# A change to a kernel

A Trainium2 kernel in Tile. Each change is traced through the code before it is run; then its result is given, and at the end why.

## The inputs

From the reference program:

~~~python
D_MODEL = 1024
BATCH = 1
SEQ = 1024
DEPTH = 2
DEC_BATCH = 8
DEC_SEQ = 8
PAST_LEN = 2048
PAGE_SIZE = 128
N_HEADS = 8
HEAD_DIM = 64
ROT_DIM = HEAD_DIM // 4
ROPE_THETA = 500000.0
CONV_WIDTH = 3
D_FF = -(-8 * D_MODEL // (3 * 256)) * 256
Q_BLOCK = 128
LN_EPS = 1e-5
SUBLN_EPS = 1e-5
ALPHA = (2 * DEPTH) ** 0.25
BETA = (8 * DEPTH) ** -0.25
SCALE = HEAD_DIM ** -0.5
ATTN_LAYER = 1
kernel_name = "hybrid_shortconv_diffattn_decoder_step"
_drawn_inputs = setup_inputs
def setup_inputs(seed: int = 0) -> dict:
    key = jax.random.key(seed)
    ks = jax.random.split(key, 24)
    D, F, f32 = D_MODEL, D_FF, jnp.float32
    n_pages = PAST_LEN // PAGE_SIZE
    n_used = DEC_BATCH * n_pages
    n_pool = n_used + max(1, n_used // 4)
    nrm = lambda k, shp: jax.random.normal(k, shp, f32)
    page_table = jax.random.permutation(ks[5], n_pool)[:n_used].astype(jnp.int32).reshape(DEC_BATCH, n_pages)
    return {
        "x_prompt": nrm(ks[0], (BATCH, SEQ, D)),
        "x_sample": nrm(ks[1], (DEC_BATCH, DEC_SEQ, D)),
        "state_conv": nrm(ks[2], (DEC_BATCH, CONV_WIDTH - 1, D)),
        "cache_k": nrm(ks[3], (n_pool, PAGE_SIZE, 2 * N_HEADS, HEAD_DIM)),
        "cache_v": nrm(ks[4], (n_pool, PAGE_SIZE, N_HEADS, 2 * HEAD_DIM)),
        "page_table": page_table,
        "w_conv_in": nrm(ks[6], (D, 3 * D)) * D ** -0.5,
        "w_conv": nrm(ks[7], (CONV_WIDTH, D)) * CONV_WIDTH ** -0.5,
        "w_conv_out": nrm(ks[8], (D, D)) * (D ** -0.5 * BETA),
        "w_qkv": nrm(ks[9], (D, 3 * D)) * D ** -0.5,
        "lambda_q1": nrm(ks[10], (HEAD_DIM,)) * 0.1,
        "lambda_k1": nrm(ks[11], (HEAD_DIM,)) * 0.1,
        "lambda_q2": nrm(ks[12], (HEAD_DIM,)) * 0.1,
        "lambda_k2": nrm(ks[13], (HEAD_DIM,)) * 0.1,
        "subln_g": 1.0 + 0.02 * nrm(ks[14], (2 * HEAD_DIM,)),
        "w_attn_out": nrm(ks[15], (D, D)) * (D ** -0.5 * BETA),
        "ln_mix_g": 1.0 + 0.02 * nrm(ks[16], (DEPTH, D)),
        "ln_mix_b": 0.02 * nrm(ks[17], (DEPTH, D)),
        "w_ffn_in": nrm(ks[18], (DEPTH, D, 2 * F)) * D ** -0.5,
        "w_ffn_out": nrm(ks[19], (DEPTH, F, D)) * (F ** -0.5 * BETA),
        "ln_ffn_g": 1.0 + 0.02 * nrm(ks[20], (DEPTH, D)),
        "ln_ffn_b": 0.02 * nrm(ks[21], (DEPTH, D)),
    }
def setup_inputs(seed=0):
    import zlib
    import numpy as np
    out = dict(_drawn_inputs(seed))
    spreads = {}
    factors = {'lambda_q1': 8.0, 'lambda_q2': 3.509, 'subln_g': 8.0}
    for name, (base, spread) in spreads.items():
        noise = np.random.default_rng([zlib.crc32(name.encode()), seed]).standard_normal(out[name].shape)
        drawn = base * np.exp(spread * noise) if base else spread * noise
        out[name] = __import__('jax').numpy.asarray(drawn.astype(out[name].dtype))
    for name, factor in factors.items():
        out[name] = (out[name] * factor).astype(out[name].dtype)
    return out
~~~

## The kernel

This version passes the check below. Parts that the changes do not touch are left out, as marked.

~~~python
import math
from contextlib import ExitStack
from itertools import chain, cycle
import concourse.bass as bass
import concourse.tile as tile
from concourse import mybir
from concourse._compat import with_exitstack
F32 = mybir.dt.float32
F32R = mybir.dt.float32r
BF16 = mybir.dt.bfloat16
I32 = mybir.dt.int32
AF = mybir.ActivationFunctionType
ALU = mybir.AluOpType
AX = mybir.AxisListType
PSUM = bass.MemoryType.PSUM
P = 128
D = 1024
KT = D // P
NS = 64
NP = 1024
NT = NS + NP
CH = ((0, 364), (364, 362), (726, 362))
TT = (0,) + tuple(NS + P * i for i in range(NP // P))
F = 2816
FT = F // P
NSEQ = 8
DS = 8
NPAGE = 16
NH = 8
NPOOL = 160
SK = NPAGE * P
ALPHA = 4.0 ** 0.25
SCALE = 0.125
EPS = 1e-5
LAM_INIT = 0.8 - 0.6 * math.exp(-0.3)
class Ring:
    def __init__(self, *pools):
        self.pools = cycle(pools)
    def tile(self, *args, **kw):
        return next(self.pools).tile(*args, **kw)
@with_exitstack
def decoder_kernel(ctx: ExitStack, tc: tile.TileContext, i_: dict, o_: dict):
    nc = tc.nc
    PE, ACT, DVE, POOL, SP = nc.tensor, nc.scalar, nc.vector, nc.gpsimd, nc.sync
    cst = ctx.enter_context(tc.tile_pool(name="cst", bufs=1))
    rawp = ctx.enter_context(tc.tile_pool(name="rawp", bufs=3))
    wsp = ctx.enter_context(tc.tile_pool(name="wsp", bufs=9))
    sml = ctx.enter_context(tc.tile_pool(name="sml", bufs=4))
    drp = ctx.enter_context(tc.tile_pool(name="drp", bufs=1, space=bass.MemoryType.DRAM))
    ident = cst.tile([P, P], F32, name="ident")
    xTh = cst.tile([P, KT, NT], F32R, name="xTh")
    xTl = cst.tile([P, KT, NT], F32R, name="xTl")
    mhalf = cst.tile([P, 1], F32, name="mhalf")
    POOL.memset(mhalf, -0.5)
    q_dram = drp.tile([NP, D], F32, name="q_dram")
    x2_dram = drp.tile([NP, D], F32, name="x2_dram")
    s2_dram = drp.tile([P, 512], F32, name="s2_dram")
    pairs = cst.tile([P, P], F32, name="pairs")
    def fv(ap):
        return ap.bitcast(F32)
    def split_to(hi, lo, src, eng=None):
        ACT.copy(hi, src)
        (eng or DVE).tensor_tensor(lo, src, fv(hi), op=ALU.subtract)
    def load_split(src, width=D, eng=None, sub=None, lo_raw=False):
        raw = rawp.tile([P, width], F32, name="raw", tag="raw")
        (eng or SP).dma_start(raw, src)
        hi = wsp.tile([P, width], F32R, name="whi", tag="w")
        lp, tag = (rawp, "raw") if lo_raw else (wsp, "w")
        lo = lp.tile([P, width], F32R, name="wlo", tag=tag)
        split_to(hi, lo, raw, sub)
        return hi, lo, raw
    def passes(ah, al, bh, bl):
        return ((ah, bh), (ah, bl), (al, bh))
    def rstd_of(src, scale, bias):
        t = sml.tile([P, 1], F32, name="rs_t", tag="rs_t")
        n = src.shape[0]
        POOL.tensor_scalar(t[:n], src, scale, bias, op0=ALU.mult, op1=ALU.add)
        r = sml.tile([P, 1], F32, name="rs_r", tag="rs_r")
        POOL.tensor_tensor(r[:n], t[:n], mhalf[:n], op=ALU.pow)
        return r
    def in_type(pin, src, consume, chunks=CH):
        wh, wl, _ = src if isinstance(src, tuple) else load_split(src)
        for c0, cw in chunks:
            ps = pin.tile([P, 512], F32, name="pin", tag="pin")
            for k in range(KT):
                for n, (a, b) in enumerate(passes(wh, wl, xTh, xTl)):
                    PE.matmul(
                        ps[:, :cw], a[:, k * P:(k + 1) * P], b[:, k, c0:c0 + cw],
                        start=(k == 0 and n == 0), stop=(k == KT - 1 and n == 2),
                    )
            consume(c0, cw, ps[:, :cw])
    def residual(a, ps, first, s):
        if first or s is not None:
            kw = {} if s is None else {"accum_out": s}
            DVE.scalar_tensor_tensor(a, a, ALPHA if first else 1.0, ps, op0=ALU.mult, op1=ALU.add, **kw)
        else:
            DVE.tensor_tensor(a, a, ps, op=ALU.add)
    def out_type(pout, st, acts, wts, first, ln=None, at=0):
        last = len(acts) - 1
        def sample():
            ss = sml.tile([P, 1], F32, name="lsms", tag="lsms", bufs=2) if ln else None
            ps = pout.tile([P, 512], F32, name="pouts", tag="pout")
            for j, ((_, _, hs), (_, _, raw)) in enumerate(zip(acts, wts)):
                for half in range(2):
                    PE.matmul(ps[half * NS:half * NS + NS, :], hs, raw[:, half * 512:half * 512 + 512],
                              start=(j == 0), stop=(j == last), skip_group_check=True)
            residual(st["s"], ps, first, ss)
            return ln_sample(pout, st, ss, ln) if ln else iter(())
        for t in range(8):
# ... lines 110 to 112 left out
            s = sml.tile([P, 2], F32, name="lsm", tag="lsm") if ln else None
            for hf in range(2):
                ps = pout.tile([P, 512], F32, name="pout", tag="pout")
# ... lines 116 to 129 left out
    def ln_prompt(st, t, s, ln):
        x = st[t]
        g, b = ln["gb"]
        nmu = sml.tile([P, 1], F32, name="nmu", tag="nmu")
        DVE.tensor_scalar(nmu, s[:, 0:1], s[:, 1:2], -1.0 / D, op0=ALU.add, op1=ALU.mult)
        junk = ln["pool"].tile([P, D], F32, name="junk", tag="gb", bufs=1)
        ss = sml.tile([P, 1], F32, name="lss", tag="lss")
# ... lines 137 to 149 left out
    def ln_sample(pout, st, s, ln):
        x = st["s"]
        gb = rawp.tile([P, 2, 512], F32, name="gbf", tag="raw")
# ... lines 153 to 158 left out
        ps = pout.tile([P, 1], F32, name="pln", tag="pout")
        PE.matmul(ps, pairs, s, start=True, stop=True)
        nmu = sml.tile([P, 1], F32, name="nmus", tag="nmus", bufs=2)
        DVE.tensor_scalar(nmu, ps, -1.0 / D, None, op0=ALU.mult)
        junk = ln["pool"].tile([P, D], F32, name="junk", tag="gb", bufs=1)
        ss = sml.tile([P, 1], F32, name="lsss", tag="lsss", bufs=2)
        ACT.activation(junk[:, :512], x, AF.Square, bias=nmu[:, 0:1], accum_out=ss)
        yield
        ps = pout.tile([P, 1], F32, name="pln", tag="pout")
        PE.matmul(ps, pairs, ss, start=True, stop=True)
        t = sml.tile([P, 1], F32, name="lts", tag="lts", bufs=2)
# ... lines 170 to 177 left out
        if ln["turn"]:
            ps = pout.tile([P, 4, 2, NS], F32, name="ptrs", tag="pout")
# ... lines 180 to 186 left out
    def to_xT(pout, x, t):
        cs = slice(NS + t * P, NS + t * P + P)
        for j in range(2):
            ps = pout.tile([P, 4, P], F32, name="ptr", tag="pout")
            for k in range(4):
                PE.transpose(ps[:, k, :], x[:, (4 * j + k) * P:(4 * j + k + 1) * P], ident)
            hi = xTh[:, 4 * j:4 * j + 4, cs]
            ACT.copy(hi, ps)
            DVE.tensor_tensor(xTl[:, 4 * j:4 * j + 4, cs], ps, fv(hi), op=ALU.subtract)
    def stream(pool, tag):
        st = {t: pool.tile([P, D], F32, name=f"{tag}{t}", tag=f"{tag}{t}") for t in range(8)}
        st["s"] = pool.tile([P, 512], F32, name=f"{tag}s", tag=f"{tag}s")
        return st
    def fold_load(dst, rows):
        for half in range(2):
            SP.dma_start(dst[half * NS:half * NS + NS, :], rows[:, half * 512:half * 512 + 512])
    def fold_store(rows, src):
        for half in range(2):
            SP.dma_start(rows[:, half * 512:half * 512 + 512], src[half * NS:half * NS + NS, :])
    def load_gb(pool, n):
        g = pool.tile([P, D], F32, name="lng", tag="lng")
        b = pool.tile([P, D], F32, name="lnb", tag="lnb")
        SP.dma_start(g, i_["ln_g"][n:n + 1, :].partition_broadcast(P))
        SP.dma_start(b, i_["ln_b"][n:n + 1, :].partition_broadcast(P))
        return g, b
    xsT = cst.tile([P, KT, NS], F32, name="xsT")
    with tc.tile_pool(name="accp", bufs=1) as accp, \
         ExitStack() as conv_stack, \
         tc.tile_pool(name="pout0", bufs=4, space=PSUM) as pout, \
         tc.tile_pool(name="pin0", bufs=4, space=PSUM) as pin:
        hp = conv_stack.enter_context(tc.tile_pool(name="hp", bufs=6, reuse_waits="tile"))
        tp = conv_stack.enter_context(tc.tile_pool(name="tp", bufs=1, reuse_waits="tile"))
        st = stream(accp, "acc")
        taps = accp.tile([P, KT, 3], F32, name="taps")
        stT = accp.tile([P, KT, NSEQ, 2], F32, name="stT")
        cpT = accp.tile([P, KT, 2], F32, name="cpT")
        csT = accp.tile([P, KT, NSEQ, 2], F32, name="csT")
        w1 = [rawp.tile([P, D], F32, name="raw", tag="raw"),
              wsp.tile([P, D], F32R, name="whi", tag="w"), wsp.tile([P, D], F32R, name="wlo", tag="w")]
        def first_half(n):
            cs = slice(n * 512, n * 512 + 512)
            ACT.dma_start(w1[0][:, cs], i_["wci"][1][:, cs])
            split_to(w1[1][:, cs], w1[2][:, cs], w1[0][:, cs])
        first = {1: (w1[1], w1[2], None)}
        off = 0
        for ci, (c0, cw) in enumerate(CH):
            for j in range(KT // 2):
                xr = hp.tile([P, 2, cw], F32, name="xr", tag="h")
                SP.dma_start(xr, i_["xT"][:, off:off + 2 * cw].rearrange("p (k t) -> p k t", k=2))
                off += 2 * cw
                if ci == 0 and j % 2 == 0:
                    first_half(j // 2)
                split_to(xTh[:, 2 * j:2 * j + 2, c0:c0 + cw], xTl[:, 2 * j:2 * j + 2, c0:c0 + cw], xr)
            if ci < 2:
                first[2 - 2 * ci] = load_split(i_["wci"][2 - 2 * ci])
        SP.dma_start(ident, i_["ident"])
        SP.dma_start(pairs, i_["pairs"])
        SP.dma_start(taps, i_["taps"])
        SP.dma_start(stT, i_["stT"])
        def conv_feature(f):
            gb = tp.tile([P, NT], F32, name="gb", tag="gb", bufs=1)
            gc = tp.tile([P, NT], F32, name="gc", tag="gc", bufs=1)
            u = tp.tile([P, 80 + 2 + NP], F32, name="u", tag="u", bufs=1)
# ... lines 250 to 252 left out
            def put_gb(c0, cw, ps):
                ACT.copy(gb[:, c0:c0 + cw], ps)
            def put_gc(c0, cw, ps):
                ACT.copy(gc[:, c0:c0 + cw], ps)
            def put_u(c0, cw, ps):
                s = 0
                if c0 == 0:
                    DVE.tensor_tensor(
                        us[:, :, 2:], ps[:, 0:NS].rearrange("p (q s) -> p q s", s=DS),
                        gc[:, 0:NS].rearrange("p (q s) -> p q s", s=DS), op=ALU.mult)
                    s = NS
                DVE.tensor_tensor(
                    u[:, 82 + c0 + s - NS:82 + c0 + cw - NS], ps[:, s:], gc[:, c0 + s:c0 + cw], op=ALU.mult)
            puts = ((1, put_gc), (2, put_u), (0, put_gb))
            for chunk in CH if f == 0 else (None,):
                for m, put in puts:
                    in_type(pin, first[m] if f == 0 else i_["wci"][3 * f + m], put, (chunk,) if chunk else CH)
            POOL.tensor_copy(cpT[:, f, :], u[:, 80 + NP:82 + NP])
            POOL.tensor_copy(csT[:, f, :, :], us[:, :, DS:])
            z = gc
            zs = z[:, 0:NS].rearrange("p (q s) -> p q s", s=DS)
            for a in range(3):
# ... lines 275 to 277 left out
                if a == 0:
                    DVE.tensor_scalar(zs, sa, tap, None, op0=ALU.mult)
                    DVE.tensor_scalar(z[:, NS:], pa, tap, None, op0=ALU.mult)
                else:
                    DVE.scalar_tensor_tensor(zs, sa, tap, zs, op0=ALU.mult, op1=ALU.add)
                    DVE.scalar_tensor_tensor(z[:, NS:], pa, tap, z[:, NS:], op0=ALU.mult, op1=ALU.add)
            DVE.tensor_tensor(z, z, gb, op=ALU.mult)
            zh = hp.tile([P, NT], F32R, name="zh", tag="h")
            zl = hp.tile([P, NT], F32R, name="zl", tag="h")
            split_to(zh, zl, z)
            zf = hp.tile([P, NS], F32, name="zf", tag="hs", bufs=5)
            POOL.tensor_copy(zf, z[:, 0:NS])
            return zh, zl, zf
        def run_chunks(pout, st, sizes, feat, wout, ln, early=None):
# ... lines 292 to 294 left out
            for f in range(n):
                pend.append((f, feat(f)))
                if f == 1 and early is not None:
                    early()
                if f == n - 1 or len(pend) == sizes[0] + 1 and len(sizes) > 1:
                    m = sizes.pop(0)
                    now, pend = pend[:m], pend[m:]
                    wts = [load_split(wout[q]) for q, _ in now]
                    out_type(pout, st, [h for _, h in now], wts, now[0][0] == 0, ln if f == n - 1 else None)
        def load_x():
            fold_load(st["s"], i_["xn"][0:NS, :])
            for t in range(8):
                SP.dma_start(st[t], i_["xn"][NS + t * P:NS + t * P + P, :])
        def norm(n, pool, gpool, turn, keep=None, keeps=lambda x: None):
            return {"n": n, "gb": load_gb(gpool, n), "pool": pool, "turn": turn, "keep": keep, "keeps": keeps}
        run_chunks(pout, st, (2, 2, 1, 3), conv_feature, i_["wco"], norm(0, tp, accp, True), load_x)
        POOL.dma_start(o_["conv_p"], cpT)
        POOL.dma_start(o_["conv_s"], csT)
        def ffn(layer, pin, pout, hp, tp, st, ln):
            def feature(f):
                sg = tp.tile([P, NT], F32, name="sg", tag="gb", bufs=1)
                hh = hp.tile([P, NT], F32R, name="hh", tag="h")
                hl = hp.tile([P, NT], F32R, name="hl", tag="h")
                hs = hp.tile([P, NS], F32, name="hs", tag="hs", bufs=5)
                def put_g(c0, cw, ps):
                    ACT.activation(sg[:, c0:c0 + cw], ps, AF.Silu)
                def put_u(c0, cw, ps):
                    cs = slice(c0, c0 + cw)
                    hf = tp.tile([P, 364], F32, name="hf", tag="hf")
                    DVE.tensor_tensor(hf[:, :cw], ps, sg[:, cs], op=ALU.mult)
                    split_to(hh[:, cs], hl[:, cs], hf[:, :cw])
                    if c0 == 0:
                        POOL.tensor_copy(hs, hf[:, 0:NS])
                in_type(pin, i_["wfi"][layer, 2 * f], put_g)
                in_type(pin, i_["wfi"][layer, 2 * f + 1], put_u)
                return hh, hl, hs
            run_chunks(pout, st, (2,) * 9 + (4,), feature, i_["wfo"][layer], ln)
        conv_stack.close()
        with tc.tile_pool(name="hf0", bufs=8, reuse_waits="tile") as hp, \
             tc.tile_pool(name="tf0", bufs=2, reuse_waits="tile") as tp:
            ffn(0, pin, pout, hp, tp, st,
                norm(1, tp, accp, "f32", x2_dram, lambda x: SP.dma_start(s2_dram, x)))
    with tc.tile_pool(name="kvp", bufs=1, reuse_waits="tile") as kvp, \
         tc.tile_pool(name="ap", bufs=1, reuse_waits="tile") as ap, \
         tc.tile_pool(name="ap2", bufs=2, reuse_waits="tile") as ap2, \
         tc.tile_pool(name="psb", bufs=2, space=PSUM) as psb, \
         tc.tile_pool(name="pss", bufs=1, space=PSUM) as pss, \
         tc.tile_pool(name="pso", bufs=1, space=PSUM) as pso, \
         tc.tile_pool(name="ps2", bufs=2, space=PSUM) as ps2, \
         tc.manual_schedule(engines={mybir.EngineType.SP}):
        kv_slot = cycle(range(6))
        def kv_tile(name, shape, dtype=F32):
            return kvp.tile(shape, dtype, name=name, tag=f"kv{next(kv_slot)}")
        w0 = [load_split(i_["wqkv"][0, kh].rearrange("p k c -> p (k c)"), eng=POOL, lo_raw=kh == 0) for kh in range(2)]
        idb = ap2.tile([P, P], BF16, name="idb", bufs=1)
        cmask = ap2.tile([P, P], BF16, name="cmask", bufs=1)
        smask = ap.tile([P, 120], F32, name="smask")
        sel = ap.tile([P, 4], F32, name="sel")
        cmb = ap.tile([P, NS], F32, name="cmb")
        ropp = ap2.tile([P, 2, 8, 16], F32, name="ropp", bufs=1)
        rops = ap.tile([P, 2, 16], F32, name="rops")
        gs = ap2.tile([P, 1], F32, name="gs", bufs=1)
        lam6 = ap2.tile([P, 6, 64], F32, name="lam6", tag="pr", bufs=4)
        lamt = lam6[:, 0:4, :]
        ptab = ap.tile([1, NSEQ * NPAGE], I32, name="ptab")
        nlam = ap2.tile([P, 1], F32, name="nlam", bufs=1)
        lsum = ap.tile([P, 2], F32, name="lsum")
        lex = ap.tile([P, 2], F32, name="lex")
        lpr = lam6[:, 4:6, :]
        ccA = ap.tile([P, 2], F32, name="ccA")
        def constants():
            for tl, nm in ((idb, "idb"), (cmask, "cmask"), (smask, "smask"), (sel, "sel"), (cmb, "cmb"),
                           (ropp, "ropp"), (rops, "rops"), (ptab, "ptab")):
                SP.dma_start(tl, i_[nm])
            SP.dma_start(gs, i_["subg"])
            SP.dma_start(lamt, i_["lam"].partition_broadcast(P))
            DVE.tensor_scalar(gs, gs, 1.0 - LAM_INIT, None, op0=ALU.mult)
            DVE.tensor_tensor(lpr, lamt[:, 0:4:2, :], lamt[:, 1:4:2, :], op=ALU.mult)
            DVE.tensor_reduce(lsum, lpr, axis=AX.X, op=ALU.add)
            ACT.activation(lex, lsum, AF.Exp)
            DVE.tensor_tensor(nlam, lex[:, 1:2], lex[:, 0:1], op=ALU.subtract)
            DVE.tensor_scalar(nlam, nlam, LAM_INIT, None, op0=ALU.subtract)
            DVE.scalar_tensor_tensor(ccA, sel[:, 2:4], nlam[:, 0:1], sel[:, 0:2], op0=ALU.mult, op1=ALU.add)
        def rope(dst, cos, sin):
            n = dst.shape[1]
            x12 = dst[..., 0:16]
            ta = ap2.tile([P, 8, 16], F32, name="ropa", tag="ropa", bufs=1)
            tb = ap2.tile([P, 8, 16], F32, name="ropb", tag="ropb", bufs=1)
            va, vb = ta[:, :n, :], tb[:, :n, :]
            DVE.tensor_tensor(va, x12, cos, op=ALU.mult)
            DVE.tensor_tensor(vb[..., 0:8], dst[..., 8:16], sin[..., 0:8], op=ALU.mult)
            DVE.tensor_tensor(vb[..., 8:16], dst[..., 0:8], sin[..., 8:16], op=ALU.mult)
            DVE.tensor_tensor(x12, va, vb, op=ALU.add)
        vs = ap.tile([P, 512], F32, name="vs")
        qT = ap.tile([P, 4, P], F32, name="qT")
        kTs = ap.tile([P, 4, P], F32, name="kTs")
        qpads = [ap.tile([P, NH, 32], F32, name=f"qpad{n}", tag=f"qpad{n}") for n in range(2)]
        for qp in qpads:
            POOL.memset(qp, 0.0)
        def turn_qk(ty, nat):
            ps = pss.tile([P, 4, P], F32, name="pst", tag="ps")
            for j in range(4):
                PE.transpose(ps[:, j, :], nat[:, j * P:(j + 1) * P], ident)
            ACT.activation((qT, kTs)[ty], ps, AF.Copy, scale=(SCALE, 1.0)[ty])
        def sample_projections():
            pend = None
            for ty in range(3):
                psq = pso.tile([P, 512], F32, name="psq", tag="po")
                for pr in range(2):
                    for kh in range(2):
                        raws = []
                        for half in range(2):
                            raw = kv_tile("raws", [P, 4, 256])
                            SP.dma_start(raw, i_["wqkv"][3 * (2 * half + pr) + ty, kh])
                            raws.append(raw)
                        for k in range(4):
                            for half in range(2):
                                PE.matmul(
                                    psq[half * NS:half * NS + NS, pr * 256:pr * 256 + 256],
                                    xsT[:, 4 * kh + k, :], raws[half][:, k, :],
                                    start=(kh == 0 and k == 0), stop=(kh == 1 and k == 3),
                                    skip_group_check=True)
                        if pend is not None:
                            turn_qk(*pend)
# ... lines 419 to 421 left out
                nat = vs if ty == 2 else ap2.tile([P, 512], F32, name="snat", tag="pr", bufs=4)
# ... lines 423 to 432 left out
        def sample_attention():
            regs = {}
            def page(name, seq, p):
                if (seq, p) not in regs:
                    g4 = 4 * (p // 4)
                    base = seq * NPAGE + g4
                    _, rs = nc.values_load_multi_w_load_instructions(
                        ptab[0:1, base:base + 4], engines=[mybir.EngineType.SP],
                        min_val=0, max_val=NPOOL - 1)
                    for n in range(4):
                        regs[(seq, g4 + n)] = rs[n]
                r = regs.pop((seq, p))
                t = kv_tile(f"{name}pg", [P, NH, P])
                src = i_["ck" if name == "k" else "cv"]
                SP.dma_start(t.rearrange("p h d -> p (h d)"),
                             src[bass.ds(r, 1)].rearrange("a p f -> (a p) f"))
                return t
            def prep(seq):
                qp = qpads[seq % 2]
                q5 = qT.rearrange("p j (f q s) -> p j f q s", f=2, q=NSEQ)
                for j in range(4):
                    for c in range(2):
                        cp = slice(c * 64, c * 64 + 64)
                        o0 = (j % 2) * 16 + c * 8
                        POOL.tensor_copy(qp[cp, j:j + 5:4, o0:o0 + 8], q5[cp, j, :, seq, :])
                S = ap.tile([P, SK + NS], F32, name="S", tag="S", bufs=1)
                mx = sml.tile([P, 5], F32, name="smx", tag="smx", bufs=2)
                return qp, S, mx
            def keys(st, seq, g4, n, ps):
                qp, S, mx = st
                kp = page("k", seq, 4 * g4 + n)
                for h2 in range(2):
                    for t in range(4):
                        PE.matmul(ps[32 * t:32 * t + 32, n, :], qp[:, 2 * t + h2, :], kp[:, 2 * t + h2, :],
                                  start=(h2 == 0), stop=(h2 == 1), skip_group_check=True)
                if n == 3:
                    DVE.tensor_reduce(mx[:, g4:g4 + 1], ps, axis=AX.XY, op=ALU.max)
                    ACT.copy(S[:, g4 * 512:g4 * 512 + 512], ps.rearrange("p a b -> p (a b)"))
            def fresh(st, seq):
                qp, S, mx = st
                ps = psb.tile([P, 512], F32, name="psN", tag="pb")
                for h2 in range(2):
                    for t in range(4):
                        h = 2 * t + h2
                        PE.matmul(ps[32 * t:32 * t + 32, 0:NS], qp[:, h, :],
                                  kTs[:, h % 4, (h // 4) * NS:(h // 4) * NS + NS],
                                  start=(h2 == 0), stop=(h2 == 1), skip_group_check=True)
                DVE.tensor_tensor(S[:, SK:], ps[:, 0:NS], smask[:, 56 - 8 * seq:120 - 8 * seq], op=ALU.add)
                DVE.tensor_reduce(mx[:, 4:5], S[:, SK:], axis=AX.X, op=ALU.max)
            def softmax(st, seq):
                qp, S, mx = st
                nm = sml.tile([P, 1], F32, name="snm", tag="snm", bufs=2)
                DVE.tensor_reduce(nm, mx, axis=AX.X, op=ALU.max, negate=True)
                l5 = sml.tile([P, 5], F32, name="sl5", tag="sl5", bufs=2)
                for g4 in range(5):
                    Sg = S[:, g4 * 512:min(g4 * 512 + 512, SK + NS)]
                    ACT.activation(Sg, Sg, AF.Exp, bias=nm[:, 0:1], accum_out=l5[:, g4:g4 + 1])
                    if g4 == 1 or g4 == 3:
                        yield
                l = sml.tile([P, 1], F32, name="sl", tag="sl", bufs=2)
                DVE.tensor_reduce(l, l5, axis=AX.X, op=ALU.add)
                rl = sml.tile([P, 1], F32, name="srl", tag="srl", bufs=2)
                DVE.reciprocal(rl, l)
                cf = sml.tile([P, 2], F32, name="scf", tag="scf", bufs=2)
                DVE.tensor_scalar(cf, ccA, rl[:, 0:1], None, op0=ALU.mult)
                PT = ap.tile([P, NPAGE, P], F32, name="PT", tag="PT", bufs=1)
                PN = ap.tile([P, P], F32, name="PN", tag="PN", bufs=1)
                S2 = ap2.tile([P, 2, NS], F32, name="S2", tag="S2", bufs=1)
# ... lines 501 to 503 left out
            def turn(sv, g4):
                S, S2, PT, PN, cf = sv
                if g4 < 4:
                    ps = psb.tile([P, 4, P], F32, name="psT", tag="pb")
                    for n in range(4):
                        c0 = (4 * g4 + n) * P
                        PE.transpose(ps[:, n, :], S[:, c0:c0 + P], ident)
                    (ACT.copy if g4 % 2 else DVE.tensor_copy)(PT[:, 4 * g4:4 * g4 + 4, :], ps)
                else:
                    ps = psb.tile([P, P], F32, name="psTN", tag="pb")
                    PE.transpose(ps, S2.rearrange("p a k -> p (a k)"), ident)
                    ACT.copy(PN, ps)
            def weigh(sv, seq, p, O):
                PT = sv[2]
                vp = page("v", seq, p)
                for t in range(4):
                    PE.matmul(O[32 * t:32 * t + 32, :], PT[:, p, 32 * t:32 * t + 32],
                              vp[:, 2 * t:2 * t + 2, :].rearrange("p h d -> p (h d)"),
                              start=(p == 0), stop=False, skip_group_check=True)
            def gather(sv, O):
                PN, cf = sv[3], sv[4]
                for t in range(4):
                    hs = slice((t // 2) * NS, (t // 2) * NS + NS)
                    PE.matmul(O[32 * t:32 * t + 32, :], PN[hs, 32 * t:32 * t + 32],
                              vs[hs, (t % 2) * 256:(t % 2) * 256 + 256],
                              start=False, stop=True, skip_group_check=True)
                os_ = ap2.tile([P, P], F32, name="osel", tag="osel", bufs=1)
                DVE.tensor_scalar(os_, O[:, 0:P], cf[:, 0:1], None, op0=ALU.mult)
                DVE.scalar_tensor_tensor(os_, O[:, P:], cf[:, 1:2], os_, op0=ALU.mult, op1=ALU.add)
                return os_
            def combine(os_):
                ps = psb.tile([NS, P], F32, name="psC", tag="pb")
                PE.matmul(ps, cmb, os_, start=True, stop=True)
                sq = ap2.tile([P, P], F32, name="sq", tag="sq", bufs=1)
                ss = sml.tile([P, 1], F32, name="sss", tag="sss", bufs=2)
                ACT.activation(sq[:NS], ps, AF.Square, accum_out=ss[:NS])
                on = ap2.tile([P, P], F32, name="son", tag="osel", bufs=1)
                ACT.copy(on[:NS], ps)
                return on, rstd_of(ss[:NS], 1.0 / P, EPS)
            def emit(onr, seq):
                on, r = onr
                POOL.tensor_scalar(on[:NS], on[:NS], r[:NS, 0:1], None, op0=ALU.mult)
                pt = psb.tile([P, NH, DS], F32, name="psOT", tag="pb")
                PE.transpose(pt.rearrange("p h s -> p (h s)"), on[:NS], ident[:NS, :NS])
                DVE.tensor_scalar(xsT[:, :, seq * DS:seq * DS + DS], pt, gs[:, 0:1], None, op0=ALU.mult)
            VLAG = 2
            st, sv, O, os_, on, ps = {}, {}, {}, {}, {}, None
            for g in range((NSEQ + 1) * NPAGE + VLAG + 6):
                seq, p = divmod(g, NPAGE)
                if 1 <= seq <= NSEQ and p < 2:
                    next(soft)
                if 1 <= seq <= NSEQ and 2 <= p <= 4:
                    for g4 in ((0, 1), (2, 3), (4,))[p - 2]:
                        turn(sv[seq - 1], g4)
                vseq, vp = divmod(g - NPAGE - VLAG, NPAGE)
                if 0 <= vseq < NSEQ:
                    if vp == 0:
                        O[vseq] = pso.tile([P, 256], F32, name="psO", tag="po")
# ... lines 562 to 564 left out
                if seq < NSEQ:
                    if p == 0:
                        st[seq] = prep(seq)
                    if p % 4 == 0:
                        ps = pss.tile([P, 4, P], F32, name="psS", tag="ps")
# ... lines 570 to 572 left out
                    if p == NPAGE - 1:
                        soft = softmax(st[seq], seq)
                        next(soft)
                if vseq >= 1 and vp == 1:
                    on[vseq - 1] = combine(os_[vseq - 1])
                if vseq >= 1 and vp == 4:
                    emit(on[vseq - 1], vseq - 1)
                yield
        samp = chain(sample_projections(), sample_attention())
        credit = [0.0]
        def step(x):
            credit[0] += x
            while credit[0] >= 1.0:
                credit[0] -= 1.0
                next(samp, None)
        RATE3 = 0.76
        with tc.manual_schedule(engines={mybir.EngineType.PE}):
            for pr in range(4):
                for ty, dst in enumerate((q_dram, o_["k_p"], o_["v_p"])):
                    his, los = [], []
                    for kh in range(2):
                        hi, lo, _ = w0[kh] if pr == ty == 0 else load_split(
                        i_["wqkv"][3 * pr + ty, kh].rearrange("p k c -> p (k c)"), eng=POOL)
                        his.append(hi)
                        los.append(lo)
                    for tg in range(2):
                        nat = ap2.tile([P, 4, 256], F32, name="nat", tag="pr", bufs=4)
                        first = pr == ty == tg == 0
                        ps = [None] * 4
                        for kh, t in [(kh, t) for kh in range(2) for t in range(4)] if first else [(None, t) for t in range(4)]:
                            t0 = TT[1 + 4 * tg + t]
                            if t % 2 == 0 and not kh:
                                ps[t] = ps[t + 1] = ps2.tile([P, 2, 512], F32, name="psqkv", tag="s2")
                            for k in range(KT) if kh is None else range(4 * kh, 4 * kh + 4):
                                cs = slice((k % 4) * 256, (k % 4) * 256 + 256)
                                for n, (a, b_) in enumerate(passes(xTh, xTl, his[k // 4], los[k // 4])):
                                    PE.matmul(ps[t][:, t % 2, :256], a[:, k, t0:t0 + P], b_[:, cs],
                                              start=(k == 0 and n == 0), stop=(k == KT - 1 and n == 2),
                                              skip_group_check=True)
                            if kh == 0:
                                continue
                            if t % 2:
                                ACT.copy(nat[:, t - 1:t + 1, :], ps[t][:, :, :256])
                            if first and t == 1:
                                constants()
                            if not first:
                                step(1 if pr == 0 and ty < 2 else RATE3)
                        if ty < 2:
                            for t in range(4):
                                rope(nat[:, t, :].rearrange("p (h d) -> p h d", d=64),
                                     ropp[:, 0, 4 * tg + t:4 * tg + t + 1, :].broadcast_to([P, 4, 16]),
                                     ropp[:, 1, 4 * tg + t:4 * tg + t + 1, :].broadcast_to([P, 4, 16]))
                        rows = slice(tg * 512, tg * 512 + 512)
                        cols = slice(pr * 256, pr * 256 + 256)
                        POOL.dma_start(dst[rows, cols].rearrange("(t p) c -> p t c", p=P), nat)
        def head_load(h):
            cols = slice(h * P, h * P + P)
            out = []
            for src, nm in ((q_dram, "qn"), (o_["k_p"], "kn"), (o_["v_p"], "vn")):
                t = (rawp if nm != "vn" else ap2).tile([P, KT, P], F32, name=nm, tag="raw" if nm != "vn" else "vn")
                POOL.dma_start(t, src[:, cols].rearrange("(t p) c -> p t c", p=P))
                out.append(t)
            return out
        def head_turn(nat):
            out = []
            for t, sc in zip(nat[:2], (SCALE, 1.0)):
                th = wsp.tile([P, KT, P], F32R, name="qth", tag="w")
                tl = wsp.tile([P, KT, P], F32R, name="qtl", tag="w")
                out.append((th, tl))
                for j in range(2):
                    ps = psb.tile([P, 4, P], F32, name="pstr", tag="pb")
                    for k in range(4):
                        PE.transpose(ps[:, k, :], t[:, 4 * j + k, :], ident)
                    js = slice(4 * j, 4 * j + 4)
                    ACT.activation(th[:, js, :], ps, AF.Copy, scale=sc)
                    DVE.scalar_tensor_tensor(tl[:, js, :], ps, sc, fv(th[:, js, :]), op0=ALU.mult, op1=ALU.subtract)
                    yield out
        def scores(q, k, i):
            n = (i + 1) * P
            nb = 1 if n <= 512 else 2
            w = n // nb
            kf = [x.rearrange("p t c -> p (t c)") for x in k]
            nms = sml.tile([P, 2], F32, name="pnm", tag="pnm")
            l = sml.tile([P, 2], F32, name="pl", tag="pl")
            Ps = []
            ps = pt = None
            svs = []
            for c in range(2):
                if nb == 2 or c == 0:
                    ps = ps2.tile([P, 2, 512], F32, name="psS2", tag="s2")
                    pt = ap2.tile([P, NP], F32, name="pexp", tag="pr", bufs=4)
                svs.append(ps[:, :, :w] if nb == 2 else ps[:, c:c + 1, :w])
                Ps.append((svs[c], pt[:, :n] if nb == 2 else pt[:, c * 512:c * 512 + n]))
            for bk in range(nb):
                for m, (a, b_) in enumerate(passes(q[0], q[1], kf[0], kf[1])):
                    for c in range(2):
                        cp = slice(c * 64, c * 64 + 64)
                        PE.matmul(svs[c][:, bk, :], a[cp, i, :], b_[cp, bk * w:bk * w + w],
                                  start=(m == 0), stop=(m == 2), skip_group_check=True)
            for c in range(2):
                PE.matmul(svs[c][:, nb - 1, w - P:w], idb, cmask, start=False, stop=True, skip_group_check=True)
                if nb == 2:
                    DVE.tensor_reduce(nms[:, c:c + 1], svs[c], axis=AX.XY, op=ALU.max, negate=True)
                elif c == 1:
                    DVE.tensor_reduce(nms, ps[:, :, :w], axis=AX.X, op=ALU.max, negate=True)
                step(RATE4)
            for c in range(2):
                sv, pv = Ps[c]
                ACT.activation(pv.rearrange("p (b w) -> p b w", b=nb), sv, AF.Exp,
                               bias=nms[:, c:c + 1], accum_out=l[:, c:c + 1])
            ls, Ps = l, [p_ for _, p_ in Ps]
            rl = sml.tile([P, 2], F32, name="prl", tag="prl")
            DVE.reciprocal(rl, ls)
            r1 = rl[:, 0:1]
            rr = sml.tile([P, 1], F32, name="prr", tag="prr")
            DVE.scalar_tensor_tensor(rr, ls[:, 0:1], rl[:, 1:2], nlam, op0=ALU.mult, op1=ALU.mult)
            DVE.scalar_tensor_tensor(Ps[0], Ps[1], rr[:, 0:1], Ps[0], op0=ALU.mult, op1=ALU.add)
            return r1, Ps[0]
        def mixed(h, i, r1, A, vn, ost):
            aT = ap2.tile([P, KT, P], F32, name="aT", tag="aT", bufs=1)
            for g4 in range(0, i + 1, 4):
                m = min(4, i + 1 - g4)
                ps = psb.tile([P, 4, P], F32, name="psaT", tag="pb")
                for k in range(m):
                    PE.transpose(ps[:, k, :], A[:, (g4 + k) * P:(g4 + k + 1) * P], ident)
                (ACT.copy if g4 == 0 else DVE.tensor_copy)(aT[:, g4:g4 + m, :], ps[:, :m, :])
            return h, i, r1, aT, vn, ost
        def values(h, i, r1, aT, vn, ost):
            po = psb.tile([P, P], F32, name="pso", tag="pb")
            for k in range(i + 1):
                PE.matmul(po, aT[:, k, :], vn[:, k, :], start=(k == 0), stop=(k == i))
            m = i % 4
            sq = ap2.tile([P, P], F32, name="sq", tag="sq", bufs=1)
            DVE.tensor_copy(ost[0][:, m, :], po)
            ACT.activation(sq, ost[0][:, m, :], AF.Square, scale=r1, accum_out=ost[1][:, m:m + 1])
            POOL.tensor_copy(ost[1][:, 4 + m:5 + m], r1)
            if m == 3:
                on, sr = ost
                r = sml.tile([P, 4], F32, name="prs", tag="prs")
                POOL.tensor_scalar(r, sr[:, 0:4], 1.0 / P, EPS, op0=ALU.mult, op1=ALU.add)
                POOL.tensor_tensor(r, r, mhalf[:, 0:1].broadcast_to([P, 4]), op=ALU.pow)
                POOL.tensor_tensor(r, r, sr[:, 4:8], op=ALU.mult)
                for k in range(4):
                    POOL.tensor_scalar(on[:, k, :], on[:, k, :], r[:, k:k + 1], None, op0=ALU.mult)
                return h, i, on
        def place(h, i, on):
            ps = psb.tile([P, 4, P], F32, name="psoT", tag="pb")
            for k in range(4):
                PE.transpose(ps[:, k, :], on[:, k, :], ident)
            cs = slice(NS + i // 4 * 512, NS + i // 4 * 512 + 512)
            pv = ps.rearrange("p a b -> p (a b)")
            ACT.activation(xTh[:, h, cs], pv, AF.Copy, scale=gs[:, 0:1])
            DVE.scalar_tensor_tensor(xTl[:, h, cs], pv, gs[:, 0:1], fv(xTh[:, h, cs]), op0=ALU.mult, op1=ALU.subtract)
        RATE4 = 0.72
        todo, late = [], [None] * 3
        nat = head_load(0)
        for turned in head_turn(nat):
            pass
        for h in range(NH):
            (q, k), vn = turned, nat[2]
            if h + 1 < NH:
                nat = head_load(h + 1)
                turn = head_turn(nat)
            for n in range(8):
                i = (n + 4) % 8
                if n % 4 == 0:
                    ost = (ap2.tile([P, 4, P], F32, name="ost", tag="ost", bufs=2),
                           ap2.tile([P, 8], F32, name="osr", tag="osr", bufs=3))
                m = mixed(*todo.pop(0)) if len(todo) == 2 else None
                todo.append((h, i, *scores(q, k, i), vn, ost))
                late.append(values(*m) if m else None)
                done = late.pop(0)
                if done:
                    place(*done)
                if n >= 4 and h + 1 < NH:
                    turned = next(turn)
        for x in todo:
            m = mixed(*x)
            late.append(values(*m))
        for done in late:
            if done:
                place(*done)
        step(200)
    with tc.tile_pool(name="accq", bufs=1, reuse_waits="tile") as accp, \
         tc.tile_pool(name="hq", bufs=8, reuse_waits="tile") as hp, \
         tc.tile_pool(name="tq", bufs=2, reuse_waits="tile") as tp, \
         tc.tile_pool(name="pin1", bufs=2, space=PSUM, reuse_waits="tile") as pin_a, \
         tc.tile_pool(name="pout1", bufs=2, space=PSUM, reuse_waits="tile") as pout_a, \
         tc.tile_pool(name="pout2", bufs=2, space=PSUM, reuse_waits="tile") as pout_b, \
         tc.tile_pool(name="pin2", bufs=2, space=PSUM, reuse_waits="tile") as pin_b:
        pin = Ring(pin_a, pin_a, pin_b, pin_b)
        pout = Ring(pout_a, pout_a, pout_b, pout_b)
        st = stream(accp, "acq")
        SP.dma_start(st["s"], s2_dram)
        for t in range(8):
            SP.dma_start(st[t], x2_dram[t * P:t * P + P, :])
        for q, heads in enumerate((range(0, 2), range(2, 4), range(4, 8))):
            wts = [load_split(i_["wao"][h]) for h in heads]
            out_type(pout if q else pout_a, st, [(xTh[:, h, :], xTl[:, h, :], xsT[:, h, :]) for h in heads], wts, q == 0,
                     norm(2, tp, accp, True) if q == 2 else None, 4 if q == 0 else 0)
        ffn(1, pin, pout, hp, tp, st, norm(3, tp, accp, False, o_["y_p"], lambda x: fold_store(o_["y_s"], x)))
_OUTS = {
    "y_p": (NP, D), "y_s": (NS, D), "conv_p": (P, KT, 2), "k_p": (NP, D), "v_p": (NP, D),
    "conv_s": (P, KT, NSEQ, 2), "k_s": (NS, D), "v_s": (NS, D),
}
def _layout(inp):
# ... lines 779 to 790 left out
    def in_tiles(w, groups):
        n = w.shape[1] // groups // P
        return c(w.reshape(KT, P, groups, n, P).transpose(3, 2, 1, 0, 4).reshape(n * groups, P, KT * P))
# ... lines 794 to 803 left out
    a["ptab"] = c(g["page_table"].reshape(1, -1))
    a["ck"] = c(g["cache_k"].reshape(NPOOL, P, NH, P).transpose(0, 3, 2, 1).reshape(NPOOL, P, D))
    a["cv"] = c(g["cache_v"].reshape(NPOOL, P, D))
    f32 = np.float32
    a["ident"] = np.eye(P, dtype=f32)
    a["pairs"] = np.tile(np.eye(NS, dtype=f32), (2, 2))
    a["idb"] = np.eye(P).astype(ml_dtypes.bfloat16)
    qi, ki = np.arange(P)[:, None], np.arange(P)[None, :]
    a["cmask"] = np.where(ki <= qi, 0.0, -1e30).astype(ml_dtypes.bfloat16)
    r = np.arange(P)
    h2, cc, s = (r // 16) % 2, (r // 8) % 2, r % 8
    j = np.arange(120)[None, :] - 56
    a["smask"] = np.where((j >= 0) & (j <= s[:, None]), 0.0, -1e30).astype(f32)
    a["sel"] = np.stack([(h2 == 0) & (cc == 0), (h2 == 1) & (cc == 0),
                         (h2 == 0) & (cc == 1), (h2 == 1) & (cc == 1)], 1).astype(f32)
    m = (2 * (r // 32) + h2) * DS + s
    a["cmb"] = (m[:, None] == np.arange(NS)[None, :]).astype(f32)
    inv = np.power(f32(500000.0), (-np.arange(0, 16, 2, dtype=f32) / f32(16)).astype(f32)).astype(f32)
    def table(pos):
        ang = (pos.astype(f32)[:, None] * inv[None, :]).astype(f32)
        co, si = np.cos(ang).astype(f32), np.sin(ang).astype(f32)
        return np.concatenate([co, co], 1), np.concatenate([-si, si], 1)
# ... lines 826 to 830 left out
def kernel(**inputs):
# ... lines 832 to 834 left out
    arrays = _layout(inputs)
    nc = bacc.Bacc("TRN2", target_bir_lowering=False, num_devices=1)
    ins = {k: nc.dram_tensor(k, v.shape, mybir.dt.from_np(v.dtype), kind="ExternalInput").ap()
           for k, v in arrays.items()}
    outs = {k: nc.dram_tensor(k, s, F32, kind="ExternalOutput").ap() for k, s in _OUTS.items()}
    with tile.TileContext(nc) as tc:
        decoder_kernel(tc, ins, outs)
    r = run_bass_kernel_spmd(nc, [arrays], core_ids=[0]).results[0]
    c = np.ascontiguousarray
    return (
        r["y_p"].reshape(1, NP, D),
        r["y_s"].reshape(NSEQ, DS, D),
        c(r["conv_p"].transpose(2, 1, 0)).reshape(1, 2, D),
        r["k_p"].reshape(1, NP, 2 * NH, 64),
        r["v_p"].reshape(1, NP, NH, P),
        c(r["conv_s"].transpose(2, 3, 1, 0)).reshape(NSEQ, 2, D),
        r["k_s"].reshape(NSEQ, DS, 2 * NH, 64),
        r["v_s"].reshape(NSEQ, DS, NH, P),
    )
~~~

## The check

Each version is built for the chip and then run in the instruction-level simulator with its race detector on. The run must end, and the outputs must be finite and agree with the reference within bounds. A version can fail by a data race, a semaphore race, a deadlock, NaN or inf, wrong values, a read of memory that it has not written, or a refusal by the build. The simulator fills memory that was never written with NaN and refuses most reads of bytes that still belong to an earlier tile. Tile gives a tile its slot at its first write; tiles of one tag take their slots in the order in which the code first writes them, while other ready work may be reordered; a deadlock over slots is found when the kernel is built.

## Change 1, to the kernel above

~~~diff
--- before.py
+++ after.py
@@ -346,8 +346,8 @@
         def kv_tile(name, shape, dtype=F32):
             return kvp.tile(shape, dtype, name=name, tag=f"kv{next(kv_slot)}")
         w0 = [load_split(i_["wqkv"][0, kh].rearrange("p k c -> p (k c)"), eng=POOL, lo_raw=kh == 0) for kh in range(2)]
-        idb = ap2.tile([P, P], BF16, name="idb", bufs=1)
-        cmask = ap2.tile([P, P], BF16, name="cmask", bufs=1)
+        idb = ap2.tile([P, 2, P], BF16, name="idb", bufs=1)
+        cmask = ap2.tile([P, 2, P], BF16, name="cmask", bufs=1)
         smask = ap.tile([P, 120], F32, name="smask")
         sel = ap.tile([P, 4], F32, name="sel")
         cmb = ap.tile([P, NS], F32, name="cmb")
@@ -363,7 +363,10 @@
         lpr = lam6[:, 4:6, :]
         ccA = ap.tile([P, 2], F32, name="ccA")
         def constants():
-            for tl, nm in ((idb, "idb"), (cmask, "cmask"), (smask, "smask"), (sel, "sel"), (cmb, "cmb"),
+            for tl, nm in ((idb, "idb"), (cmask, "cmask")):
+                for c in range(2):
+                    SP.dma_start(tl[c * 64:c * 64 + 64], i_[nm].rearrange("(r p) k -> p r k", r=2))
+            for tl, nm in ((smask, "smask"), (sel, "sel"), (cmb, "cmb"),
                            (ropp, "ropp"), (rops, "rops"), (ptab, "ptab")):
                 SP.dma_start(tl, i_[nm])
             SP.dma_start(gs, i_["subg"])
@@ -669,13 +672,17 @@
                         cp = slice(c * 64, c * 64 + 64)
                         PE.matmul(svs[c][:, bk, :], a[cp, i, :], b_[cp, bk * w:bk * w + w],
                                   start=(m == 0), stop=(m == 2), skip_group_check=True)
+            for r in range(2):
+                for c in range(2):
+                    cp = slice(c * 64, c * 64 + 64)
+                    PE.matmul(svs[c][:, nb - 1, w - P + 64 * r:w], idb[cp, r, :], cmask[cp, r, 64 * r:],
+                              start=False, stop=(r == 1), skip_group_check=True)
             for c in range(2):
-                PE.matmul(svs[c][:, nb - 1, w - P:w], idb, cmask, start=False, stop=True, skip_group_check=True)
                 if nb == 2:
                     DVE.tensor_reduce(nms[:, c:c + 1], svs[c], axis=AX.XY, op=ALU.max, negate=True)
                 elif c == 1:
                     DVE.tensor_reduce(nms, ps[:, :, :w], axis=AX.X, op=ALU.max, negate=True)
-                step(RATE4)
+            step(2 * RATE4)
             for c in range(2):
                 sv, pv = Ps[c]
                 ACT.activation(pv.rearrange("p (b w) -> p b w", b=nb), sv, AF.Exp,
@@ -724,7 +731,7 @@
             ACT.activation(xTh[:, h, cs], pv, AF.Copy, scale=gs[:, 0:1])
             DVE.scalar_tensor_tensor(xTl[:, h, cs], pv, gs[:, 0:1], fv(xTh[:, h, cs]), op0=ALU.mult, op1=ALU.subtract)
         RATE4 = 0.72
-        todo, late = [], [None] * 3
+        todo, late, m = [], [None] * 3, None
         nat = head_load(0)
         for turned in head_turn(nat):
             pass
@@ -738,14 +745,16 @@
                 if n % 4 == 0:
                     ost = (ap2.tile([P, 4, P], F32, name="ost", tag="ost", bufs=2),
                            ap2.tile([P, 8], F32, name="osr", tag="osr", bufs=3))
-                m = mixed(*todo.pop(0)) if len(todo) == 2 else None
-                todo.append((h, i, *scores(q, k, i), vn, ost))
-                late.append(values(*m) if m else None)
-                done = late.pop(0)
-                if done:
-                    place(*done)
-                if n >= 4 and h + 1 < NH:
-                    turned = next(turn)
+                with tc.manual_schedule(engines={mybir.EngineType.PE}):
+                    todo.append((h, i, *scores(q, k, i), vn, ost))
+                    late.append(values(*m) if m else None)
+                    done = late.pop(0)
+                    if done:
+                        place(*done)
+                    if n >= 4 and h + 1 < NH:
+                        turned = next(turn)
+                    m = mixed(*todo.pop(0)) if len(todo) == 3 else None
+        late.append(values(*m))
         for x in todo:
             m = mixed(*x)
             late.append(values(*m))
~~~

### Trace

1. The hunks, in order.
- Hunk 1: `idb` and `cmask` go from [P, P] to [P, 2, P] bf16 in `ap2`, bufs=1.
- Hunk 2: `constants()` loads each with two SP DMAs into partitions 0-63 and 64-127 from a rearranged DRAM source.
- Hunk 3: the mask matmul in `scores` becomes four K=64 matmuls into the `ps2` tiles (tag "s2"), and the two `step(RATE4)` calls become one `step(2 * RATE4)`.
- Hunk 4: `m` starts as None.
- Hunk 5: the loop body goes inside `tc.manual_schedule` for PE. `mixed` moves to the end of the trip at `len(todo) == 3`, `values` uses the previous trip's `m`, and one `values(*m)` follows the loop. Tags touched: "pr", "aT", "pb", "ost", "osr", "vn", "prl".

2. Hunks 1 and 2.
- Growth is 2 × 256 = 512 bytes per partition.
- `"(r p) k -> p r k", r=2` on [128, 128] gives [64, 2, 128], so `tl[c*64+p, r, k]` = source row 64r+p.
- The destination `tl[c*64:c*64+64]` has the same shape, takes its partitions from dim 0, and is bf16 on both sides, so SP needs no cast.
- The two DMAs cover all 128 partitions, and `constants()` runs in the first projection, ahead of any `scores`.

3. Hunk 3, values.
- The output is `idb[cp, r, :].T @ cmask[cp, r, 64r:]`. Row q gets cmask[q, 64r:] for q in 64r..64r+63, and zero otherwise.
- r=0 writes 128 columns, w-128..w, and masks rows 0-63. r=1 writes 64 columns, w-64..w, from `cmask[cp, 1, 64:]`, also 64 wide.
- Rows 64-127 on key columns 0-63 get nothing, and `ki <= qi` makes the mask 0 there.
- For i=0, w=128 gives 0:128 and 64:128. For i=4, n=640, nb=2, w=320 gives 192:320 and 256:320 of bank 1.
- `start=False` adds onto columns whose bits the score matmuls set. The sum equals the old mask.

4. Hunk 3, banks. Can two row tiles write one bank?
- c=0 uses rows 0-63 and c=1 uses rows 64-127. The Trainium skill, "PSUM — Partial Sum Buffer", states that different row tiles must not access one bank at the same time.
- With nb=1, `svs[c] = ps[:, c:c+1, :w]` puts c in bank c of a [P, 2, 512] fp32 tile. With nb=2 each c has its own tile.
- Within one `scores` call each bank is therefore written only by row tile c, by the score matmuls and the mask matmuls alike.
- `step` is called after the reduces. The credit gained is 1.44 per call, as before, and the sample work uses `pss`, `pso` and `psb`, not "s2".

5. Hunk 5, software pipeline. With T = 8h+n, the order in trip T is scores(T), values(T-3), place, turn, mixed(T-2).
- T=0 and T=1 leave `todo` at length 1 and 2, with m None.
- T=2 reaches length 3 and pops item 0, and T=3 runs values(0).
- After T=63, m is item 61, `late.append(values(*m))` consumes it, and the tail handles 62 and 63. All 64 items are covered.
- `late` keeps a delay of three, so a group ending at item 4g+3 is placed at trip 4g+9.

6. "aT", bufs=1. mixed(T-2) writes it at the end of trip T, after values(T-3) has read the previous tile in that trip. Program order matches the single slot.

7. "pr", bufs=4. How many `pexp` tiles are live when scores(T) writes?
- Before, mixed(T-2) came first, so T-1 and T were live. Now T-2, T-1 and T are live.
- Items with i=4..7 (n=0..3) allocate two tiles each. Only c=0's tile is read by `mixed`, and c=1's is released after the combining `scalar_tensor_tensor`.
- At trip 2 (i=6), A0 and A1 are held and two new tiles are needed: 4 of 4. This fits if any free slot may be taken.
- Under strict rotation, tile number 4 would wait for tile 0 (A0), whose reader is mixed(0) on PE at the end of trip 2. The first write of that tile is ACT's Exp, not a PE instruction.
- Between them on PE stand values(-1) (none) and, in later trips, `place` and the turn. In a middle trip, values(T-3) ends with `ACT.activation(sq, ...)`, and its "pb" tile is released by `DVE.tensor_copy`.
- `manual_schedule` names only PE, so that ACT and DVE work can go ahead of a blocked Exp. mixed(T-2) needs only the combine of T-2, already done, so it runs and frees the slot. Neither reading gives a cycle.

8. "ost", bufs=2.
- Group g is first written by values(4g) at trip 4g+3 and last read by `place` at trip 4g+9.
- Group g+2 needs that slot at trip 4g+11. Trip 9 precedes trip 11, so the slot is free in PE order.
- "osr" (bufs=3) is last read in values(4g+3) at trip 4g+6, earlier still.

9. "vn", bufs=2.
- `head_load(h+1)` is traced at the start of head h and needs the slot of vn(h-1).
- The last read of vn(h-1) is values(8h-1) at trip 8h+2.
- The DMA is issued from POOL, which is not under manual order, and its first reader is values(8h+8) at trip 8h+11. The load waits three trips, one more than before, and no PE instruction ahead of trip 8h+2 depends on it.

10. "prl", bufs=4. `r1` of item T is last read in values(T) at trip T+3.
- scores(T+3) writes its `rl` just before, so T..T+3 are live: 4 of 4.
- scores(T+4) needs T's slot, which was released in trip T+3.

11. PSUM under fixed PE order.
- "s2" has 2 slots. With nb=2, scores(T+1) needs both Exp of trip T done. Those need "pr" slots, which by step 7 are free by mixed(T-2), placed on PE before scores(T+1).
- "pb" has 2 slots. Each tile in `values`, `place`, `head_turn`, `mixed`, `turn`, `fresh`, `combine` and `emit` is written by PE and evacuated within the same call from inputs produced earlier in program order.
- "w": q and k of heads h and h+1 make 8 of 9 tiles, as before.
- The sample steps keep their own order, so the SP page loads and the six "kv" slots are consumed in trace order. Some driver lines (562-564, 570-572) are left out.

12. Shared tags with the sample path. "sq" (bufs=1) is written and released inside `values` or `combine`. "pr" is also used by `snat` in the sample projections. The projection loop makes 92 `step` calls at 0.76 or 1, about 70 advances, so the projections come well before `scores`. Lines 419-421 and 423-432 are left out.

13. Weighing. The mask arithmetic is unchanged, and the new tiles are fully written before they are read. No certain fault was found. The riskiest new access is the Exp write into "pr" with four slots full while PE order is fixed. It is closed by c=1's tile being released at `DVE.scalar_tensor_tensor(Ps[0], Ps[1], ...)` and by `mixed(*todo.pop(0))` standing ahead of the next `scores` on PE. A build-time slot deadlock is the remaining possibility. The forecast is a pass.

Verdict before the run: it passes the check (chance of passing: 80 in 100).

### Result

The version passed the check. It also gave the right result on a Trainium2 chip.

## Why change 1 passed

A near version failed with a data race:

~~~text
PsumBankConflict: PSUM bank conflict (core 0): PE WRITE(psS2_14422) and the earlier PE WRITE(psS2_14422) both use PSUM bank 5, partitions 0-31, and nothing orders them: the earlier instruction is PE instruction #9717 and engine PE is only synchronized with PE instructions through #9703. PSUM collision: two Tensor Engine matmuls from different row tiles (stationary operands at SBUF partitions 0 and 64, tiling mode 64x128) write the same PSUM bank quadrant (partitions 0-127 and 0-127) without ordering. The PE array runs different row tiles of one tiling mode concurrently; on trn2 this is NRT error 1004 (PSUM_COLLISION) at 4 or more fp32 columns per matmul and silently wrong sums at 1-2 columns [cut]
~~~

From that version to this one:

~~~diff
--- before.py
+++ after.py
@@ -347,6 +347,6 @@
             return kvp.tile(shape, dtype, name=name, tag=f"kv{next(kv_slot)}")
         w0 = [load_split(i_["wqkv"][0, kh].rearrange("p k c -> p (k c)"), eng=POOL, lo_raw=kh == 0) for kh in range(2)]
-        idb = ap2.tile([P, P], BF16, name="idb", bufs=1)
-        cmask = ap2.tile([P, P], BF16, name="cmask", bufs=1)
+        idb = ap2.tile([P, 2, P], BF16, name="idb", bufs=1)
+        cmask = ap2.tile([P, 2, P], BF16, name="cmask", bufs=1)
         smask = ap.tile([P, 120], F32, name="smask")
         sel = ap.tile([P, 4], F32, name="sel")
@@ -364,5 +364,8 @@
         ccA = ap.tile([P, 2], F32, name="ccA")
         def constants():
-            for tl, nm in ((idb, "idb"), (cmask, "cmask"), (smask, "smask"), (sel, "sel"), (cmb, "cmb"),
+            for tl, nm in ((idb, "idb"), (cmask, "cmask")):
+                for c in range(2):
+                    SP.dma_start(tl[c * 64:c * 64 + 64], i_[nm].rearrange("(r p) k -> p r k", r=2))
+            for tl, nm in ((smask, "smask"), (sel, "sel"), (cmb, "cmb"),
                            (ropp, "ropp"), (rops, "rops"), (ptab, "ptab")):
                 SP.dma_start(tl, i_[nm])
@@ -670,8 +673,9 @@
                         PE.matmul(svs[c][:, bk, :], a[cp, i, :], b_[cp, bk * w:bk * w + w],
                                   start=(m == 0), stop=(m == 2), skip_group_check=True)
-            for c, r in ((0, 0), (1, 1), (0, 1), (1, 0)):
-                rp = slice(r * 64, r * 64 + 64)
-                PE.matmul(svs[c][:, nb - 1, w - P:w], idb[rp, :], cmask[rp, :], start=False, stop=(c != r),
-                          skip_group_check=True)
+            for r in range(2):
+                for c in range(2):
+                    cp = slice(c * 64, c * 64 + 64)
+                    PE.matmul(svs[c][:, nb - 1, w - P + 64 * r:w], idb[cp, r, :], cmask[cp, r, 64 * r:],
+                              start=False, stop=(r == 1), skip_group_check=True)
             for c in range(2):
                 if nb == 2:
~~~

The change could most easily have broken at the causal mask, once it is split into K=64 matmuls. The Trainium skill, "PSUM — Partial Sum Buffer", states that different row tiles must not access one PSUM bank at the same time.

The near version sliced the stationary operand by `rp`, the mask half. With `((0, 0), (1, 1), (0, 1), (1, 0))`, each `svs[c]` bank was written from `idb[rp, :]` at partition 0 and at partition 64. The message reports this: two PE writes to `psS2_14422`, bank 5, stationary operands at partitions 0 and 64, tiling mode 64x128, unordered. The exact pair is not named. By the code, the later write can only be a mask matmul with `c != r`, since these come last and are the only writes into a bank of `svs[c]` from the other row tile.

This version slices by `cp`: `idb[cp, r, :], cmask[cp, r, 64 * r:]`. Within one `scores` call the banks of `svs[c]` are then written from row tile c alone, like the score matmuls on `a[cp, i, :]`. The loop `SP.dma_start(tl[c * 64:c * 64 + 64], ...)` makes that possible by placing both 64-row halves, indexed by `r`, in each partition half. The original `idb, cmask` matmul used all 128 rows and was no second 64-row tile.

The chip run of this version gave the right result. The near version on a chip: not run.

The trace in hindsight. The forecast was right. Step 4 decided it: within one `scores` call each bank "written only by row tile c", with steps 2 and 3 confirming layout and sum.

Step 12 holds as a rounded figure in "92 `step` calls at 0.76 or 1, about 70 advances": 12 calls pass 1 and 80 pass 0.76, a total of 72.8, so 72 advances. Step 7 is false in one detail: `values` does not end with `ACT.activation(sq, ...)`, since `POOL.tensor_copy(ost[1][:, 4 + m:5 + m], r1)` follows it, and more POOL work when `m == 3`.

Steps 11 and 12 rested partly on left-out lines. Steps 7 and 9 assumed that `manual_schedule` fixes only the engine it names. The build and run settle the slot-deadlock doubt over "pr", "prl", "vn" and "s2". Step 13 ranked the "pr" write as riskiest; the near version shows the row-tile bank rule was.

To carry over. When a 128-row matmul is split into 64-row pieces that accumulate into a PSUM bank, list the start partition of the stationary operand for every 64-row matmul writing that bank. All that write the same bank quadrant in one tiling mode must be the same row tile unless something orders them.
